# A change to a kernel

A Trainium2 kernel in raw Bass. Each change is traced through the code before it is run; then its result is given, and at the end why.

## The inputs

From the reference program:

~~~python
D_MODEL = 1024
BATCH = 1
SEQ = 512
DEPTH = 2
DEC_BATCH = 8
DEC_SEQ = 16
PAST_LEN = 256
CHUNK = 64
N_EVEN = (DEPTH + 1) // 2
N_ODD = DEPTH // 2
RMS_EPS = 1e-6
LN_EPS = 1e-5
CONF_DIM = 512
CONF_WIDTH = 31
SSD_HEADS = 8
SSD_HEAD_DIM = 64
SSD_DIM = SSD_HEADS * SSD_HEAD_DIM
SSD_STATE = 128
SSD_GROUPS = 2
SSD_CONV = 4
SSD_XBC = SSD_DIM + 2 * SSD_GROUPS * SSD_STATE
SSD_CHUNK = CHUNK
EV_PROJ = 2 * CONF_DIM + SSD_DIM + SSD_XBC + SSD_HEADS
EV_MIX = CONF_DIM + SSD_DIM
SC_DIM = 512
SC_WIDTH = 3
FOX_HEADS = 8
FOX_HEAD_DIM = 64
FOX_DIM = FOX_HEADS * FOX_HEAD_DIM
Q_BLOCK = 128
OD_PROJ = 3 * SC_DIM + 3 * FOX_DIM + FOX_HEADS
OD_MIX = SC_DIM + FOX_DIM
MEM_TOKENS = 256
MEM_HEADS = 4
MEM_HEAD_DIM = 128
MEM_DIM = MEM_HEADS * MEM_HEAD_DIM
FFN_DIM = -(-8 * D_MODEL // (3 * 256)) * 256
kernel_name = 'hybrid_stream_encoder_step'
~~~

The reference program's inputs, by name, type and shape:

~~~text
x_prompt: float32 [1, 512, 1024]
x_sample: float32 [8, 16, 1024]
state_conf_conv: float32 [1, 8, 30, 512]
state_ssd_conv: float32 [1, 8, 3, 1024]
state_ssd: float32 [1, 8, 8, 64, 128]
state_sconv: float32 [1, 8, 2, 512]
cache_fox_k: float32 [1, 8, 256, 8, 64]
cache_fox_v: float32 [1, 8, 256, 8, 64]
cache_fox_logf: float32 [1, 8, 256, 8]
cache_mem_k: float32 [2, 8, 256, 4, 128]
cache_mem_v: float32 [2, 8, 256, 4, 128]
mem_prompt: float32 [1, 256, 1024]
norm_mix_g: float32 [2, 1024]
norm_cross_g: float32 [2, 1024]
norm_mem_g: float32 [2, 1024]
norm_ffn_g: float32 [2, 1024]
ev_w_in: float32 [1, 1024, 2568]
ev_w_out: float32 [1, 1024, 1024]
conf_dw_w: float32 [1, 31, 512]
conf_dw_b: float32 [1, 512]
conf_ln_g: float32 [1, 512]
conf_ln_b: float32 [1, 512]
ssd_conv_w: float32 [1, 4, 1024]
ssd_conv_b: float32 [1, 1024]
ssd_dt_bias: float32 [1, 8]
ssd_a_log: float32 [1, 8]
ssd_d: float32 [1, 8]
ssd_norm_g: float32 [1, 512]
od_w_in: float32 [1, 1024, 3080]
od_w_out: float32 [1, 1024, 1024]
sconv_w: float32 [1, 3, 512]
fox_q_norm_g: float32 [1, 64]
fox_k_norm_g: float32 [1, 64]
fox_f_bias: float32 [1, 8]
xa_wq: float32 [2, 1024, 512]
xa_wk: float32 [2, 1024, 512]
xa_wv: float32 [2, 1024, 512]
xa_wo: float32 [2, 512, 1024]
xa_q_norm_g: float32 [2, 128]
xa_k_norm_g: float32 [2, 128]
ffn_w1: float32 [2, 1024, 2816]
ffn_w3: float32 [2, 1024, 2816]
ffn_w2: float32 [2, 2816, 1024]
~~~

## The kernel

This version passes the check below. Parts that the changes do not touch are left out, as marked.

~~~python
from contextlib import ExitStack
import numpy as np
import concourse.bass as bass
from concourse import mybir
F32 = mybir.dt.float32
F32R = mybir.dt.float32r
BF16 = mybir.dt.bfloat16
ALU = mybir.AluOpType
ACT = mybir.ActivationFunctionType
AX_X = mybir.AxisListType.X
P = 128
D = 1024
KD = D // P
SEQ, REQ, STEP = 512, 8, 16
NS = REQ * STEP
T = SEQ + NS
# ... lines 17 to 19 left out
PASSES = (4, 5, 5, 4, 4)
PLAIN = PASSES[0]
GK = max(PASSES)
CONF, CW = 512, 31
XBC, XW = 1024, 4
SC, SW = 512, 3
NH = 8
HD = 64
MH, MT = 4, 256
CPROMPT, CREQ = CW - 1 + SEQ, CW - 1 + STEP
CONF_ROW = CPROMPT + REQ * CREQ
XPROMPT, XREQ = XW - 1 + SEQ, XW - 1 + STEP
XBC_ROW = XPROMPT + REQ * XREQ
# ... lines 33 to 38 left out
RING = 4
WCH = 2048
# ... lines 41 to 50 left out
PAR = {}
# ... lines 52 to 65 left out
TILE0 = {k: v[0] for k, v in TILE.items() if k != "_"}
APPLIED, NORM, _a, _m = {}, [], 0, 0
# ... lines 68 to 74 left out
    APPLIED[_n] = _a
# ... lines 76 to 86 left out
        elif _n not in ADDS:
# ... lines 88 to 93 left out
CHUNKS, CHUNK, PIECE0 = [], {}, {"_": 0}
def _chunks(name, count, width, ends):
    CHUNK[name] = len(CHUNKS)
# ... lines 97 to 112 left out
USE = {_u: _i for _i, _u in enumerate(USES)}
# ... lines 114 to 146 left out
def xbc_tile(j):
    return TILE0["xbc"] + j
def fv_tile(c):
    return TILE0["fva"] + c if c < NCH - 1 else TILE0["fvb"]
def z_tile(j):
    return TILE0["z" + "ab"[j // 2]] + j % 2
FQK = [0, 4, 1, 5, 2, 6, 3, 7]
FOX = [("prompt", j, qt) for j in range(NH // 2) for qt in reversed(range(4))]
# ... lines 155 to 164 left out
NX = 10
# ... lines 166 to 169 left out
def build(nc, dram):
    ctx = ExitStack()
    with ctx:
        def sb(name, shape):
            return ctx.enter_context(nc.sbuf_tensor(name, shape, F32))
        def sem(name):
            return ctx.enter_context(nc.semaphore(name))
        const = sb("const", [P, CONST["_"]])
        par = sb("par", [P, PAR["_"]])
        def cst(name, rows=P):
            o, n = CONST[name]
            return const[0:rows, o:o + n]
        def cstb(name, rows=P):
            return cst(name, rows).bitcast(BF16)
# ... lines 184 to 189 stand in the diff
        ring = sb("ring", [P, RING, WCH])
        work = sb("work", [P, 4, T])
        sq = work[:, 0:2, :]
        with nc.sbuf_tensor("rstd_split", [P, 2, T], F32R) as rstd_r:
            pass
        rstd = sb("rstd", [P, 2, T])
        tmp = work[:, 2:4, :]
# ... lines 197 to 208 left out
        ARENA = 24064
        with nc.sbuf_tensor("front", [P, KD * T + ARENA], F32) as front:
# ... lines 211 to 223 left out
        def overlay(name, at, *shape):
            with ExitStack() as over:
                if at:
                    over.enter_context(nc.sbuf_tensor(name + "_room", [P, at], F32))
                return over.enter_context(nc.sbuf_tensor(name, [P, *shape], F32R))
# ... lines 229 to 231 left out
        od_rows_r = overlay("od_rows", ODD, 8 * T)
        od_w = overlay("od_weights", OD_W, 2, KD, P)
        fox_hi = overlay("fox_high", FQK_AT, 4, T)
        fox_low = overlay("fox_low", FV_AT + NCH * 512, 2, T)
        fv_hi = overlay("fv_high", FV_HI, KD, 512)
        ev_lo = overlay("ev_low", 0, KD, T)
# ... lines 238 to 243 stand in the diff
        with nc.sbuf_tensor("front_r", [P, KD * T + ARENA], F32R) as front_r:
            def split_rows(at, *shape):
                n = int(np.prod(shape))
                return front_r[:, KD * T + at:KD * T + at + n].rearrange("p (s k t) -> p s k t", s=shape[0], k=shape[1])
        hs = ctx.enter_context(nc.sbuf_tensor("h_split", [P, 2, KD, T], F32R))
        ctx.enter_context(nc.sbuf_tensor("rows_room", [P, GS_AT - 2 * KD * T], F32R))
        gs = ctx.enter_context(nc.sbuf_tensor("g_split", [P, 2, GK, T], F32R))
        ws = ctx.enter_context(nc.sbuf_tensor("w_split", [P, 2, 2, KD * P], F32R))
# ... lines 252 to 266 left out
        aglu = r(4, CONF_ROW)
        xbcp = r(KD, XBC_ROW)
        scan_room = r.at
        zs = r(4, T)
        memx = arena[:, scan_room:scan_room + KD * MT].rearrange("p (k m) -> p k m", k=KD)
        acc = r(4, T)
# ... lines 273 to 357 left out
        def fv_piece(i):
            half = slice(4 * (i % 2), 4 * (i % 2) + 4)
            src = ring[:, (CHUNK["fv"] + i // 2) % RING, :].rearrange("p (k n) -> p k n", k=KD)[:, half]
            return src, fv_hi[:, half, i // 2 * 256:(i // 2 + 1) * 256], fv_low(i // 2)[:, half]
        def evout_piece(i):
            at = (CHUNK["evout"] + i // 2) % RING
# ... lines 364 to 369 stand in the diff
                       for w in (ring, ring_r))
            return src, od_w[:, i % 2], lo
        gate = [work[:, 2, :], work[:, 3, :]]
# ... lines 373 to 375 left out
        FLOG_ROWS = 64 + 32 + NH
# ... lines 377 to 385 left out
        G = [ctx.enter_context(nc.psum_tensor(f"G{i}", [P, 1024], F32)) for i in range(2)]
# ... lines 387 to 389 left out
        HT = T // 2
        GF = [G[i][:, 512 - HT:512 + HT] for i in range(2)]
# ... lines 392 to 408 left out
        od_rows_hi, od_rows, od_high, od_split = map(sem, ("od_rows_hi", "od_rows", "od_high", "od_split"))
        op_high, op_low, sum_ready, up_done = map(sem, ("op_high", "op_low", "sum_ready", "up_done"))
        row_norm, row_sum, row_diff, row_high, row_low = map(
            sem, ("row_norm", "row_sum", "row_diff", "row_high", "row_low"))
        a_read, b_read, copied, c11_read, c12_read, c22_ready, g_left = map(
# ... lines 414 to 419 stand in the diff
        wo_high, wo_split = sem("wo_high"), sem("wo_split")
        rtok_done, fv_high_done, fv_split, wf_ready = map(sem, ("rtok_done", "fv_high_done", "fv_split", "wf_ready"))
        h_hi, q_eps, silu = map(sem, ("h_hi", "q_eps", "silu"))
        ones_in, const_in, par_in, mem_in, pads_in = map(
            sem, ("ones_in", "const_in", "par_in", "mem_in", "pads_in"))
        x_in = [sem(f"x_in{i}") for i in range(KD // 2)]
        chunk_in = [sem(f"chunk_in{i}") for i in range(RING)]
        tile_done = sem("tile_done")
        read = [sem(f"read{i}") for i in range(2)]
# ... lines 429 to 433 left out
        added = sem("added")
        stat_read, rstd_ready = sem("stat_read"), sem("rstd_ready")
# ... lines 436 to 442 stand in the diff
        scan_x, scan_b, scan_l, scan_e, scan_y, scan_s, scan_run = map(
            sem, ("scan_x", "scan_b", "scan_l", "scan_e", "scan_y", "scan_s", "scan_run"))
        btok_ready, lm_ready, ee_ready, run_off = map(sem, ("btok_ready", "lm_ready", "ee_ready", "run_off"))
        xdt_ready, xdte_ready, pm_ready, y_read, state_ready = map(
            sem, ("xdt_ready", "xdte_ready", "pm_ready", "y_read", "state_ready"))
        skip_ready, crun_ready, run_decayed, run_state, run_added = map(
# ... lines 449 to 451 left out
        fox_done, fox_neg, fox_exp, fox_norm = map(sem, ("fox_done", "fox_neg", "fox_exp", "fox_norm"))
        turn_done, turn_read, value_done, value_read = map(
            sem, ("turn_done", "turn_read", "value_done", "value_read"))
        neg_ready, prob_ready, qblk_ready = map(sem, ("neg_ready", "prob_ready", "qblk_ready"))
# ... lines 456 to 458 left out
        sc_out = sem("sc_out")
        y_out, last_done, last_read = map(sem, ("y_out", "last_done", "last_read"))
# ... lines 461 to 469 stand in the diff
            eng.wait_ge(read[n % 2], n // 2 + 1)
        def padded(buf, j, pad, prompt, req, off):
            a = buf[:, j, off:off + SEQ]
            b = buf[:, j, prompt:prompt + REQ * req].rearrange("p (r t) -> p r t", r=REQ)
            return a, b[:, :, off:off + STEP]
        def piece(name, u, s):
# ... lines 476 to 481 left out
            parts = [split_weights(name, s, part).rearrange("p (k n) -> p k n", k=KD) for part in range(2)]
# ... lines 483 to 508 left out
        def up_operand(l, f, i):
            if f < PLAIN:
                w = ring[:, CHUNK[f"up{l}", f] % RING, :].rearrange("p (k n) -> p k n", k=KD)
                hi, lo = (ws[:, i, part, :].rearrange("p (k n) -> p k n", k=KD) for part in range(2))
# ... lines 513 to 544 left out
        def runs(ap):
            return ap.rearrange("p (r t) -> p r t", r=REQ)
        @block.sync
        def _(sp):
# ... lines 549 to 551 left out
            def load(c, idx, free):
                array, _, width, _ = CHUNKS[c]
# ... lines 554 to 567 left out
            sp.dma_start(const[:, EARLY:], dram["const"][:, EARLY:]).then_inc(const_in, 16)
            def short_conv_states():
                sp.wait_ge(sc_in, 16 * 4)
                for j in range(4):
                    read_wait(sp, TILE0["cgu"] + 2 * j + 1)
                    sp.dma_start(dram["o_sc_p"][:, j], cgu[:, j, SEQ:SEQ + SW - 1]).then_inc(sc_out, 16)
                    sp.dma_start(dram["o_sc_s"][:, j], cgu[:, j, SPROMPT:].rearrange(
                        "p (r t) -> p r t", r=REQ)[:, :, STEP:]).then_inc(sc_out, 16)
            for c in range(2, len(CHUNKS)):
                if c == CHUNK["fqk"]:
# ... lines 578 to 583 stand in the diff
                    sp.dma_start(dram["o_y"][:, j, 0:HT], x[:, j, 0:HT]).then_inc(y_out, 16)
                sp.wait_ge(down_read, LAYERS * DOWNS - KD + j + 1)
                at = HT if j == KD - 1 else 0
                sp.dma_start(dram["o_y"][:, j, at:T], x[:, j, at:T]).then_inc(y_out, 16)
            sp.wait_ge(y_out, 16 * (KD + 1))
        @block.gpsimd
        def _(pool):
            stores = [0]
            def store(dst, src, early=False):
                pool.dma_start(dst, src).then_inc(early_outs if early else outs, 16)
                stores[0] += not early
# ... lines 595 to 597 left out
            for j in range(4):
                pool.dma_start(aglu[:, j, CPROMPT:].rearrange("p (r t) -> p r t", r=REQ)[:, :, 0:CW - 1],
                               dram["conf_state"][:, j]).then_inc(pads_in, 16)
            for j in range(KD):
                pool.dma_start(xbcp[:, j, XPROMPT:].rearrange("p (r t) -> p r t", r=REQ)[:, :, 0:XW - 1],
                               dram["xbc_state"][:, j]).then_inc(pads_in, 16)
            def memory_keys(l):
                for i in range(l * MH, (l + 1) * MH):
                    key = mkT[:, l, i % MH, :]
                    pool.wait_ge(rstd_ready, i + (3 if l else 2))
                    nc.gpsimd.tensor_tensor(key, key, rstd[:, (i + (0 if l else 1)) % 2, 0:MT], ALU.mult).then_inc(pool_self, 1)
# ... lines 609 to 632 stand in the diff
            read_wait(pool, TILE0["mv1"])
            read_wait(pool, TILE0["mv1"] + 1)
            store(dram["o_mv"], mv[:, :, :, :])
            pool.wait_ge(state_ready, NCH - 1)
            store(dram["o_ssd_p"], hT)
            for i in range(2, 8):
                pool.wait_ge(ev_high, i - 1)
                src, hi, lo = evout_piece(i)
                nc.gpsimd.tensor_tensor(lo, src, hi.bitcast(F32), ALU.subtract).then_inc(ev_split, 1)
# ... lines 642 to 653 left out
            def output_low(l, i):
                pool.wait_ge(wo_high, 4 * l + i + 1)
                src, hi, lo = wo_chunk(l, i)
# ... lines 657 to 681 left out
            def low_part(q):
                pool.wait_ge(high, PIECE0["cgu"] + q + 1)
                name, u, s = PIECES1[q]
                src, hi, lo = piece(name, u, s)
# ... lines 686 to 743 left out
        def _(pe):
            nsq, nready, nstat = [0], [0], [0]
            nS, nQ = [0, 0], [0, 0]
            def mm(out, lhsT, rhs, start, stop, **kw):
                return nc.tensor.matmul(out, lhsT, rhs, start=start, stop=stop, **kw)
            def chunk(c):
                pe.wait_ge(chunk_in[c % RING], 16 * (c // RING + 1))
                return c % RING
            def begin(n, before=None):
                pe.wait_ge(read[n % 2], n // 2 if before is None else before)
                return G[n % 2]
            def project(n, wslot, col, KT, rhs, cols=256, width=T, normed=None, halfway=None, scaled=None):
                out = begin(n)
                wide = min(512, width)
                for k in range(KT):
                    if normed is not None:
                        pe.wait_ge(applied, normed + k)
                    if scaled is not None:
                        pe.wait_ge(scaled, k + 1)
                    w = ring[:, wslot, k * cols + col:k * cols + col + P]
                    first, last = k == 0, k == KT - 1
                    m = mm(out[:, 0:wide], w, rhs(k)[:, 0:wide], first, last)
                    if width > 512:
                        m = mm(out[:, 512:width], w, rhs(k)[:, 512:width], first, last)
                    if halfway is not None and k == KT // 2 - 1:
                        m.then_inc(halfway, 1)
                m.then_inc(tile_done, 1)
            def split_product(n, slot, p, KT, rhs, weights="up", before=None, normed=None, start=0, stop=True):
# ... lines 772 to 775 left out
                for k in range(KT):
                    if normed is not None:
                        pe.wait_ge(applied, normed + k)
                    for wpart, xpart in ((0, 0), (0, 1), (1, 0)):
                        w = split_weights(weights, slot, wpart)[:, k * P:(k + 1) * P]
                        for f in range(2):
                            fr = slice(f * HT, (f + 1) * HT)
# ... lines 783 to 786 left out
            def rows(buf):
                return lambda k: buf[:, k, :]
# ... lines 789 to 811 left out
            def projections(name, tiles, KT, rhs, cols=256, after=None, norm=None):
                normed = APPLIED[norm] - KD + 1 if norm else None
                for n in range(tiles):
                    if n % 2 == 0:
                        s = chunk(CHUNK[name] + n // 2)
                    project(TILE0[name] + n, s, n % 2 * P, KT, rhs, cols=cols, normed=None if n else normed)
                    if after:
                        after(n)
            def residual_stat(name, width=T):
                pe.wait_ge(added, ADDED0[name] + KD - 2)
# ... lines 822 to 835 stand in the diff
                read_wait(pe, n_parts)
                pe.wait_ge(const_in, 16)
                mm(out[0:NH, 0:512], cst("d8"), parts[:, 0:512], True, True)
                mm(out[0:NH, 512:T], cst("d8"), parts[:, 512:T], True, True).then_inc(tile_done, 1)
            def frame_major(n, lhs, sa, sc, beside):
# ... lines 841 to 853 left out
            def memory_keys(l):
                for n in range(4):
                    if n % 2 == 0:
                        s = chunk(CHUNK[f"mk{l}"] + n // 2)
                    project(TILE0[f"mk{l}"] + n, s, n % 2 * P, KD, lambda k: memh[:, l, k, :], width=MT,
                            normed=1 if l and n == 0 else None, scaled=mem_scaled if l == 0 and n == 0 else None)
                    if l == 0 and n == 1:
                        total = rstd[:, nstat[0] % 2, :]
                        last = sq[:, 1, :]
# ... lines 863 to 866 left out
                        for m2 in range(2):
                            fr = slice(m2 * P, (m2 + 1) * P)
# ... lines 869 to 878 left out
            def memory_values(l):
                sa, sc = chunk(CHUNK[f"mv{l}"]), chunk(CHUNK[f"mv{l}"] + 1)
                beside = [{}, {}] if l else [{2: lambda: key_stat(0, 2), 5: lambda: key_stat(0, 3)},
                                             {5: lambda: residual_stat("x")}]
                for m2 in range(2):
                    frame_major(TILE0[f"mv{l}"] + m2, lambda k: memh[:, l, k, m2 * P:(m2 + 1) * P], sa, sc, beside[m2])
            def conv_stat(adds):
                pe.wait_ge(conv_added, adds)
# ... lines 887 to 901 stand in the diff
            out = begin(n)
            pe.wait_ge(const_in, 16)
            pe.wait_ge(de_ready, 1)
            for v in range(2):
                for c in range(NCH):
                    at = (v * NCH + c) * NH
# ... lines 908 to 916 stand in the diff
                fr = slice(c * P, (c + 1) * P)
                pe.wait_ge(btok_ready, c)
                for j in range(4):
                    m = nc.tensor.transpose(scan_X[:, j * P:(j + 1) * P], xbcc[:, j, fr], ident)
# ... lines 921 to 945 left out
            def scan_outputs(c):
                fr, b = slice(c * P, (c + 1) * P), c % 2
# ... lines 948 to 1441 left out
        def _(act):
            nsq, nsum, nstat, nself = [0], [0], [0], [0]
            def A(*a, **k):
                return nc.scalar.activation(*a, **k)
# ... lines 1446 to 1473 left out
            def evacuate(dst, n, func=ACT.Copy, width=T, out=G):
                tile_wait(act, n)
                A(dst, out[n % 2][:, 0:width], func).then_inc(read[n % 2], 1)
# ... lines 1477 to 1494 left out
            def high_part(name, u, s, done, count, i=0):
# ... lines 1496 to 1499 left out
                src, hi, _ = piece(name, u, s)
# ... lines 1501 to 1507 left out
            def operand_high(l, f, i):
# ... lines 1509 to 1513 left out
                src, hi, _ = up_operand(l, f, i)
                A(hi, src, ACT.Copy).then_inc(op_high, 1)
            def down_high(l, p, j):
# ... lines 1517 to 1519 left out
                src, hi, _ = piece(name, j, j % 2)
# ... lines 1521 to 1526 left out
            def memory_scales():
# ... lines 1528 to 1531 left out
                A(r, QF[:, 0:MT], ACT.Ln, scale=1.0 / D, bias=small[:, 0:1]).then_inc(stat_read, 1)
                act.wait_ge(stat_read, nstat[0])
                own(A(mem_eps, r, ACT.Exp))
                A(r, r, ACT.Exp, scale=-0.5).then_inc(rstd_ready, 1)
            def memory_values(l, m2):
                if l:
                    evacuate(mv[:, l, m2, :], TILE0[f"mv{l}"] + m2, width=512)
                    return
# ... lines 1540 to 1547 stand in the diff
                n, key = TILE0["mk0"] + j, mkT[:, 0, j, :]
                evacuate(key, n, width=MT)
                if j == 1:
                    memory_scales()
                read_wait(act, n)
                square(key, MT)
                if j == 2:
                    inv_std(1, 1.0 / P, 5, MT)
            for j in range(1, 4):
                inv_std(1, 1.0 / P, 5, MT)
# ... lines 1558 to 1586 stand in the diff
            A(dtb[:, 2, :], dtb[:, 2, :], ACT.Ln, bias=small[0:NH, 2:3]).then_inc(dt_log, 1)
# ... lines 1588 to 1614 stand in the diff
            tile_wait(act, n)
# ... lines 1616 to 1621 stand in the diff
            act.wait_ge(h_free, 1)
            for k in range(4):
                act.wait_ge(applied, APPLIED["var"] - 3 + k)
                A(h[:, k, :], acc[:, k, :], ACT.Silu, scale=pr("lng", k), bias=pr("lnb", k)).then_inc(mixed, 1)
            z_gate(3)
            log_exp_table()
            act.wait_ge(early_outs, 16 * EARLY_OUTS)
            act.wait_ge(outs, 16 * CONV_OUTS)
            RUN = NCH - 1
            def chunk_squares(c):
                fr = slice(c * P, (c + 1) * P)
# ... lines 1633 to 1665 left out
            def evout_high(i):
                c = CHUNK["evout"] + i // 2
                if i >= 4:
                    tile_wait(act, TILE0["evout"] + i - 2)
                act.wait_ge(chunk_in[c % RING], 16 * (c // RING + 1))
                src, hi, _ = evout_piece(i)
# ... lines 1672 to 1679 left out
            def cross_and_ffn(l):
                act.wait_ge(outs, 16 * (ODD_OUTS if l else SCAN_OUTS))
                first = NX * l
# ... lines 1683 to 1925 left out
        def _(dve):
# ... lines 1927 to 1967 left out
            def low_row(out, j, gain, rows):
                dve.wait_ge(h_hi, rows + j + 1)
                hi, lo = (out[part][j] if isinstance(out, list) else out[:, part, j, :] for part in range(2))
# ... lines 1971 to 1973 left out
            def low_part(name, u, s, i=0):
                dve.wait_ge(high, i * (2 * RING) + (PIECE0[name] + 2 * u + s + 1))
                src, hi, lo = piece(name, u, s)
# ... lines 1977 to 2002 left out
            for k in range(KD):
                v.scalar_tensor_tensor(out=memh[:, 1, k, :], in0=memx[:, k, :], scalar=pr("mem1", k),
                                       in1=rstd[:, 0, 0:MT], op0=ALU.mult, op1=ALU.mult).then_inc(applied, 1)
            add_key_eps(2)
            add_key_eps(3)
            nnorm[0] += 5
            for i in range(KD // 2):
# ... lines 2010 to 2016 stand in the diff
                tile_wait(dve, n)
                v.tensor_scalar(dtb[:, 1, :], G[n % 2][0:NH, 0:T], pr("dtb", 0, NH), None, ALU.add)\
                    .then_inc(read[n % 2], 1)
                read_wait(dve, n)
                v.scalar_tensor_tensor(out=dtb[:, 2, :], in0=dtb[:, 1, :], scalar=-1.0, in1=dtb[:, 1, :],
                                       op0=ALU.mult, op1=ALU.max).then_inc(dt_abs, 1)
            def subtract_mean():
                m = nnorm[0]
                dve.wait_ge(rstd_ready, m + 1)
                for k in range(4):
                    v.tensor_tensor(acc[:, k, :], acc[:, k, :], rstd[:, m % 2, :], ALU.subtract)\
                        .then_inc(applied, 1)
                nnorm[0] += 1
# ... lines 2030 to 2046 stand in the diff
            for j in range(4):
                n = TILE0["glu"] + 2 * j
# ... lines 2049 to 2061 stand in the diff
                dve.wait_ge(mk_applied, NORM[m - 2][1])
                for k in range(1, 4):
                    ready(k)
# ... lines 2065 to 2071 stand in the diff
                dve.wait_ge(const_in, 16)
                v.tensor_copy(hot[:, 0:NH], cst("d8"))
                v.tensor_scalar(hot[:, NH:2 * NH], cst("d8"), -1.0, None, ALU.mult)
# ... lines 2075 to 2099 left out
            for j in range(KD):
                if j == 3:
                    subtract_mean()
                if j == 4:
# ... lines 2104 to 2122 stand in the diff
            for k in range(4):
                v.tensor_tensor(acc[:, k, :], acc[:, k, :], rstd[:, m % 2, :], ALU.mult).then_inc(applied, 1)
            nnorm[0] += 1
            read_wait(dve, TILE0["tok"])
            dve.wait_ge(early_outs, 16 * EARLY_OUTS)
            dve.wait_ge(outs, 16 * CONV_OUTS)
# ... lines 2129 to 2146 left out
            def scan_results(c):
                fr, b = slice(c * P, (c + 1) * P), c % 2
# ... lines 2149 to 2195 left out
            def cross_and_ffn(l):
# ... lines 2197 to 2403 left out
                def down_low(p, j):
                    name = f"down{l}{p}"
                    dve.wait_ge(high, PIECE0[name] + j + 1)
                    src, hi, lo = piece(name, j, j % 2)
                    v.tensor_tensor(lo, src, hi.bitcast(F32), ALU.subtract).then_inc(split, 1)
                for p, n in enumerate(PASSES):
# ... lines 2410 to 2414 left out
                    last = p == len(PASSES) - 1
# ... lines 2416 to 2439 left out
            def run_state_sums(step):
                g = 4 * (step // 2) + step % 2
                rows = h0T[:, g:g + 3:2, :]
# ... lines 2443 to 2449 left out
            def evout_rows(j):
                if j == 0:
                    dve.wait_ge(ev_used, 2)
                    evout_low_rows(range(4, 6))
                    tile_wait(dve, TILE0["evout"] + 1)
                    evout_low_rows(range(6, KD))
                query_row(0, "evout", j)
# ... lines 2457 to 2462 stand in the diff
            cross_and_ffn(0)
            m = nnorm[0]
            odd_std, odd_var = rstd[:, m % 2, :], rstd[:, (m + 1) % 2, :]
            nnorm[0] += 1
            def fv_low_part(i):
                dve.wait_ge(fv_high_done, i + 1)
                src, hi, lo = fv_piece(i)
                v.tensor_tensor(lo, src, hi.bitcast(F32), ALU.subtract).then_inc(fv_split, 1)
# ... lines 2471 to 2713 left out
    par = np.zeros((P, PAR["_"]), f32)
# ... lines 2715 to 2725 left out
    put("cw", taps(a["conf_dw_w"][0]))
# ... lines 2727 to 2729 left out
    put("xw", taps(a["ssd_conv_w"][0]))
# ... lines 2731 to 2788 left out
    dram = {k[3:]: nc.dram_tensor(k, v.shape, F32, kind="ExternalInput").ap() for k, v in arrays.items()}
    for k, s in out_shapes.items():
        dram[k] = nc.dram_tensor(k, s, F32, kind="ExternalOutput").ap()
# ... lines 2792 to 2813 left out
~~~

## The check

Each version is built for the chip and then run in the instruction-level simulator with its race detector on. The run must end, and the outputs must be finite and agree with the reference within bounds. A version can fail by a data race, a semaphore race, a deadlock, NaN or inf, wrong values, a read of memory that it has not written, or a refusal by the build. The simulator fills memory that was never written with NaN and refuses most reads of bytes that still belong to an earlier tile.

## Change 1, to the kernel above

~~~diff
--- before.py
+++ after.py
@@ -184,6 +184,8 @@
         def pr(name, i=0, rows=P):
             o = PAR[name][0] + i
             return par[0:rows, o:o + 1]
+        with nc.sbuf_tensor("resid_split", [P, KD, T], F32R) as x_hi:
+            pass
         x = sb("resid", [P, KD, T])
         with nc.sbuf_tensor("ring_split", [P, RING, WCH], F32R) as ring_r:
             pass
@@ -238,6 +240,13 @@
         EV_AT = 4 * CONF_ROW + KD * XBC_ROW
         ev_hi = overlay("ev_high", KD * T + EV_AT, KD, T)
         ev_w = overlay("ev_weights", KD * T + ARENA - 2 * KD * P, 2, KD, P)
+        ZS_AT = 4 * CONF_ROW + KD * XBC_ROW
+        XBCC_AT = ZS_AT + 8 * T
+        SPARE_AT = XBCC_AT + 2 * KD * MT
+        assert SPARE_AT + KD * P <= XBCC_AT + KD * T
+        in_w = overlay("in_weights", KD * T + ZS_AT, 2, KD, P)
+        in_w_spare = overlay("in_weights_spare", KD * T + SPARE_AT, KD, P)
+        in_w_last = overlay("in_weights_last", KD * T + REQ * 512, KD, P)
         rows7 = overlay("ffn_rows", 0, PRODUCTS, 2, 4, T // 2)
         raw7 = front[:, 0:GS_AT].rearrange("p (o s k t) -> p o s k t", o=PRODUCTS, s=2, k=4)
         raw14 = front[:, 0:GS_AT].rearrange("p (o k t) -> p o k t", o=2 * PRODUCTS, k=4)
@@ -364,6 +373,18 @@
             src, lo = (w[:, at, :].rearrange("p (k n) -> p k n", k=KD)[:, :, i % 2 * P:(i % 2 + 1) * P]
                        for w in (ring, ring_r))
             return src, ev_w[:, i % 2], lo
+        EVEN = [("glu", i) for i in range(1, 8)] + [("xbc", i) for i in range(8)] + [("z", i) for i in range(4)]
+        def even_piece(q):
+            name, i = EVEN[q]
+            at = (CHUNK[name] + i // 2) % RING
+            src, lo = (w[:, at, :].rearrange("p (k n) -> p k n", k=KD)[:, :, i % 2 * P:(i % 2 + 1) * P]
+                       for w in (ring, ring_r))
+            hi = {("z", 2): in_w_spare[:, :, :], ("z", 3): in_w_last[:, :, :]}.get((name, i), in_w[:, i % 2])
+            return src, hi, lo
+        def even_tile(q):
+            name, i = EVEN[q]
+            return z_tile(i) if name == "z" else TILE0[name] + i
+        XBC0, Z0 = EVEN.index(("xbc", 0)), EVEN.index(("z", 0))
         def odout_piece(i):
             at = (CHUNK["odout"] + i // 2) % RING
             src, lo = (w[:, at, :].rearrange("p (k n) -> p k n", k=KD)[:, :, i % 2 * P:(i % 2 + 1) * P]
@@ -414,6 +435,8 @@
             sem, ("a_read", "b_read", "copied", "c11_read", "c12_read", "c22_ready", "g_left"))
         g_raw, g_high, g_ready, down_done, down_read = map(
             sem, ("g_raw", "g_high", "g_ready", "down_done", "down_read"))
+        in_rows_hi, in_rows_half, in_rows, in_high, in_low, in_split, first_tap, x_back = map(
+            sem, ("in_rows_hi", "in_rows_half", "in_rows", "in_high", "in_low", "in_split", "first_tap", "x_back"))
         ev_rows_hi, ev_used, ev_rows, ev_high, ev_split = map(
             sem, ("ev_rows_hi", "ev_used", "ev_rows", "ev_high", "ev_split"))
         mem_scaled, mem_tok, mem_key_eps = map(sem, ("mem_scaled", "mem_tok", "mem_key_eps"))
@@ -436,7 +459,7 @@
         applied = sem("applied")
         mk_applied, pool_self = sem("mk_applied"), sem("pool_self")
         small_ready, outs = sem("small_ready"), sem("outs")
-        conv, xconv, xbc_done = sem("conv"), sem("xconv"), sem("xbc_done")
+        conv, xfirst, xconv, xbc_done = map(sem, ("conv", "xfirst", "xconv", "xbc_done"))
         mixed, conv_added, h_free, early_outs = map(sem, ("mixed", "conv_added", "h_free", "early_outs"))
         dt_abs, dt_log, cs_ready, de_ready = map(sem, ("dt_abs", "dt_log", "cs_ready", "de_ready"))
         state_in, gated, gn_squared, gn_added = map(sem, ("state_in", "gated", "gn_squared", "gn_added"))
@@ -461,9 +484,11 @@
         sc_in, flog_in, f_abs, f_log, f_ready, gbc = map(
             sem, ("sc_in", "flog_in", "f_abs", "f_log", "f_ready", "gbc"))
         block = ctx.enter_context(nc.Block())
-        EARLY_OUTS, CONV_OUTS = 8 + 2, 14
+        EARLY_OUTS, CONV_OUTS = 8 + 6, 10
         SCAN_OUTS = CONV_OUTS + 2 + 2
         ODD_OUTS = SCAN_OUTS + 3
+        TAPS = [(j, w, i) for j in range(4) for w in range(1, CW) for i in range(2)]
+        TAP = {tap: at for at, tap in enumerate(TAPS)}
         def tile_wait(eng, n):
             eng.wait_ge(tile_done, n + 1)
         def read_wait(eng, n):
@@ -578,6 +603,10 @@
                     short_conv_states()
                 idx = CHUNKS[c][1]
                 load(c, slice(idx, idx + 1), slot_free(c))
+                if c == CHUNK["evout"] + 3:
+                    tile_wait(sp, z_tile(3))
+                    for k in range(0, KD, 2):
+                        sp.dma_start(x[:, k:k + 2, :], dram["x"][:, k:k + 2, :]).then_inc(x_back, 16)
             for j in range(KD):
                 if j == KD - 1:
                     sp.wait_ge(last_read, 1)
@@ -609,24 +638,36 @@
                     pool.wait_ge(pool_self, i + 1)
                     nc.gpsimd.tensor_scalar(key, key, pr(f"xk{l}"), 1.0, ALU.mult, ALU.mult)\
                         .then_inc(mk_applied, 1)
+            def even_low(q):
+                pool.wait_ge(in_high, q + 1)
+                src, hi, lo = even_piece(q)
+                nc.gpsimd.tensor_tensor(lo, src, hi.bitcast(F32), ALU.subtract).then_inc(in_split, 1)
             memory_keys(0)
             pool.wait_ge(pads_in, 16 * 12)
+            even_low(2)
             for j in range(4):
+                for q in ((3,), (4, 5), (6,), ())[j]:
+                    even_low(q)
                 read_wait(pool, TILE0["glu"] + 2 * j + 1)
                 store(dram["o_conf_p"][:, j], aglu[:, j, SEQ:SEQ + CW - 1], early=True)
                 store(dram["o_conf_s"][:, j], aglu[:, j, CPROMPT:].rearrange(
                     "p (r t) -> p r t", r=REQ)[:, :, STEP:], early=True)
             memory_keys(1)
+            even_low(XBC0)
+            even_low(XBC0 + 1)
             for j in range(KD):
                 if j == 6:
                     pool.wait_ge(early_outs, 16 * EARLY_OUTS)
-                    pool.wait_ge(conv, 8 * CW)
+                    pool.wait_ge(conv, len(TAPS))
                     pool.wait_ge(xbc_done, 1)
                     pool.dma_start(h0T, dram["ssd_state"]).then_inc(state_in, 16)
                 read_wait(pool, xbc_tile(j))
-                store(dram["o_xbc_p"][:, j], xbcp[:, j, SEQ:SEQ + XW - 1], early=j == 0)
+                store(dram["o_xbc_p"][:, j], xbcp[:, j, SEQ:SEQ + XW - 1], early=j <= 2)
                 store(dram["o_xbc_s"][:, j], xbcp[:, j, XPROMPT:].rearrange(
-                    "p (r t) -> p r t", r=REQ)[:, :, STEP:], early=j == 0)
+                    "p (r t) -> p r t", r=REQ)[:, :, STEP:], early=j <= 2)
+                even_low(XBC0 + j + 2)
+            for i in range(2, 4):
+                even_low(Z0 + i)
             stores_landed()
             pool.wait_ge(mk_applied, LAYERS * MH)
             store(dram["o_mk"], mkT[:, :, :, :])
@@ -822,14 +863,35 @@
                 nready[0] += KD - 1
                 stat(0, 2, ones, width, src=rstd[:, nstat[0] % 2, :])
                 stat(1, 2, ones, width)
-            def narrow(n, wname, rows_of):
+            def narrow(n, wname, *parts):
                 out = begin(n)
                 pe.wait_ge(par_in if wname == "wdt" else wf_ready, 16 if wname == "wdt" else 1)
+                steps = [(rows_of, k) for rows_of in parts for k in range(KD)]
+                for at, (rows_of, k) in enumerate(steps):
+                    q, o = k % 4, PAR[wname][0] + k * NH
+                    first, last = at < 4, at >= len(steps) - 4
+                    rows, w = slice(32 * q, 32 * q + 32), par[:, o:o + 32]
+                    mm(out[rows, 0:512], w, rows_of[:, k, 0:512], first, last, tile_position=(0, 32 * q))
+                    m = mm(out[rows, 512:T], w, rows_of[:, k, 512:T], first, last, tile_position=(0, 32 * q))
+                m.then_inc(tile_done, 1)
+            def even_split(q):
+                n = even_tile(q)
+                begin(n)
+                out = GF[n % 2]
+                if q < 2:
+                    pe.wait_ge(in_low, q + 1)
+                else:
+                    pe.wait_ge(in_split, q - 1)
+                _, w_hi, w_lo = even_piece(q)
                 for k in range(KD):
-                    q, o = k % 4, PAR[wname][0] + k * NH
-                    rows, w = slice(32 * q, 32 * q + 32), par[:, o:o + 32]
-                    mm(out[rows, 0:512], w, rows_of[:, k, 0:512], k < 4, k >= 4, tile_position=(0, 32 * q))
-                    m = mm(out[rows, 512:T], w, rows_of[:, k, 512:T], k < 4, k >= 4, tile_position=(0, 32 * q))
+                    if q == 0:
+                        pe.wait_ge(in_rows, k + 1)
+                    for part, (w, rhs) in enumerate(((w_hi, x_hi), (w_hi, ev_lo), (w_lo, x_hi))):
+                        for f in range(2):
+                            fr = slice(f * HT, (f + 1) * HT)
+                            m = mm(out[:, fr], w[:, k, :], rhs[:, k, fr], k + part == 0, k == KD - 1 and part == 2)
+                    if q == len(EVEN) - 1 and k == KD // 2 - 1:
+                        m.then_inc(h_free, 1)
                 m.then_inc(tile_done, 1)
             def narrow_sum(n, n_parts, parts):
                 out = begin(n)
@@ -887,15 +949,19 @@
                 stat(0, 1, ones, src=rstd[:, nstat[0] % 2, :])
             memory_keys(0)
             memory_values(0)
-            projections("glu", 8, KD, rows(h), norm="mix0")
-            narrow(TILE0["dtp"], "wdt", h)
+            project(TILE0["glu"], chunk(CHUNK["glu"]), 0, KD, rows(h), normed=APPLIED["mix0"] - KD + 1, halfway=in_rows_half)
+            for q in range(XBC0):
+                even_split(q)
+            narrow(TILE0["dtp"], "wdt", x_hi[:, :, :].bitcast(F32), ev_lo[:, :, :].bitcast(F32))
             memory_keys(1)
             narrow_sum(TILE0["dt"], TILE0["dtp"], dt_parts)
             memory_values(1)
-            projections("xbc", 8, KD, rows(h), after=lambda n: n == 5 and conv_stat(3))
-            s = chunk(CHUNK["z"])
+            for n in range(8):
+                even_split(XBC0 + n)
+                if n == 5:
+                    conv_stat(3)
             for n in range(2):
-                project(z_tile(n), s, n % 2 * P, KD, rows(h))
+                even_split(Z0 + n)
             nready[0] += 4
             conv_stat(6)
             n = TILE0["tok"]
@@ -908,9 +974,8 @@
                     nc.tensor.transpose(out[:, at:at + NH], dtb[:, 1 + v, c * P:(c + 1) * P], ident[0:NH, 0:NH])
             mm(out[:, 512:512 + NSEG * NH], ones[0:NH, :], cdiag[:, :, :].rearrange("p a b -> p (a b)"), True, True)\
                 .then_inc(tile_done, 1)
-            s = chunk(CHUNK["z"] + 1)
             for n in range(2, 4):
-                project(z_tile(n), s, n % 2 * P, KD, rows(h), halfway=h_free if n == 3 else None)
+                even_split(Z0 + n)
             RUN, CSK = NCH - 1, 64 + NH
             hotb, selb = cstb("hotb", CSK), cstb("selb", CSK)
             def scan_ahead(c):
@@ -1540,8 +1605,9 @@
                 n = TILE0["mv0"] + m2
                 tile_wait(act, n)
                 A(mv[:, 0, m2, :], G[n % 2][:, 0:512], ACT.Copy, scale=mem_rtok[:, m2:m2 + 1]).then_inc(read[n % 2], 1)
-            def memory(l):
+            def memory(l, beside):
                 head_norms(lambda j: mkT[:, l, j, :], TILE0[f"mk{l}"], 4, 1.0 / P, MT)
+                beside()
                 for m2 in range(2):
                     memory_values(l, m2)
             for j in range(4):
@@ -1558,29 +1624,72 @@
             for k in range(KD):
                 act.wait_ge(x_in[k // 2], 16)
                 square(x[:, k, :])
+            def even_high(q):
+                name, i = EVEN[q]
+                c = CHUNK[name] + i // 2
+                act.wait_ge(chunk_in[c % RING], 16 * (c // RING + 1))
+                if (name, i) == ("z", 3):
+                    act.wait_ge(xconv, 2 * (XW - 1) * 3)
+                    act.wait_ge(early_outs, 16 * EARLY_OUTS)
+                elif q >= 2 and (name, i) != ("z", 2):
+                    tile_wait(act, even_tile(q - 2))
+                src, hi, _ = even_piece(q)
+                A(hi, src, ACT.Copy).then_inc(in_high, 1)
+            def conv_first(j):
+                n = TILE0["glu"] + 2 * j + 1
+                act.wait_ge(par_in, 16)
+                act.wait_ge(small_ready, 3)
+                act.wait_ge(pads_in, 16 * 12)
+                read_wait(act, n)
+                prompt, requests = padded(aglu, j, 0, CPROMPT, CREQ, 0)
+                A(acc[:, j, 0:SEQ], prompt, ACT.Identity, scale=pr("cw", j * CW), bias=pr("cb", j))
+                A(runs(acc[:, j, SEQ:T]), requests, ACT.Identity, scale=pr("cw", j * CW), bias=pr("cb", j))\
+                    .then_inc(first_tap, 1)
             memory_values(0, 0)
+            act.wait_ge(applied, APPLIED["mem"])
+            even_high(0)
             residual_inv_std(2)
             memory_values(0, 1)
+            for k in range(KD):
+                act.wait_ge(applied, APPLIED["mem"] + k + 1)
+                A(x_hi[:, k, :], h[:, k, :], ACT.Copy).then_inc(in_rows_hi, 1)
+            even_high(1)
             t0 = TILE0["glu"]
             for j in range(4):
                 if j >= 2:
                     read_wait(act, t0 + 2 * (j - 2) + 1)
-                evacuate(tmp[:, j % 2, :], t0 + 2 * j, ACT.Sigmoid)
+                evacuate(tmp[:, j % 2, :], t0 + 2 * j, ACT.Sigmoid, out=GF if j else G)
+                for q in ((2,), (3, 4), (5, 6), ())[j]:
+                    even_high(q)
+                if j < 3:
+                    conv_first(j)
             act.wait_ge(par_in, 16)
             evacuate(dt_parts, TILE0["dtp"])
+            conv_first(3)
             log_exp_table()
-            memory(1)
+            memory(1, lambda: [even_high(XBC0 + i) for i in range(2)])
             def xbc_rows(j):
                 n = xbc_tile(j)
                 tile_wait(act, n)
                 a, b = padded(xbcp, j, XW - 1, XPROMPT, XREQ, XW - 1)
-                A(a, G[n % 2][:, 0:SEQ], ACT.Copy)
-                A(b, runs(G[n % 2][:, SEQ:T]), ACT.Copy).then_inc(read[n % 2], 1)
+                A(a, GF[n % 2][:, 0:SEQ], ACT.Copy)
+                A(b, runs(GF[n % 2][:, SEQ:T]), ACT.Copy).then_inc(read[n % 2], 1)
+                even_high(XBC0 + j + 2)
+            def xbc_first(j):
+                read_wait(act, xbc_tile(j))
+                if j >= 2:
+                    act.wait_ge(xbc_done, j - 1)
+                prompt, requests = padded(xbcp, j, 0, XPROMPT, XREQ, 0)
+                tap, bias = pr("xw", j * XW), pr("xb", j)
+                A(tmp[:, j % 2, 0:SEQ], prompt, ACT.Identity, scale=tap, bias=bias)
+                A(runs(tmp[:, j % 2, SEQ:T]), requests, ACT.Identity, scale=tap, bias=bias).then_inc(xfirst, 1)
             def xbc_silu(j):
-                act.wait_ge(xconv, 2 * XW * (j + 1))
+                act.wait_ge(xconv, 2 * (XW - 1) * (j + 1))
                 A(xbcc[:, j, :], tmp[:, j % 2, :], ACT.Silu).then_inc(xbc_done, 1)
             def z_gate(j):
-                evacuate(zs[:, j, :], z_tile(j), ACT.Silu)
+                evacuate(zs[:, j, :], z_tile(j), ACT.Silu, out=GF)
+                if j < 2:
+                    even_high(Z0 + j + 2)
             act.wait_ge(dt_abs, 1)
             own(A(dtb[:, 2, :], dtb[:, 2, :], ACT.Exp, scale=-1.0))
             A(small[0:NH, 3:4], pr("alog", 0, NH), ACT.Exp)
@@ -1588,27 +1697,34 @@
             act.wait_ge(applied, APPLIED["mem"])
             for j in range(6):
                 xbc_rows(j)
+                if j < 2:
+                    xbc_first(j)
             for j in range(2):
                 xbc_silu(j)
+                xbc_first(j + 2)
             r = sums(1)
             A(r, QF[:, 0:T], ACT.Copy).then_inc(stat_read, 1)
             act.wait_ge(stat_read, nstat[0])
             A(r, r, ACT.Copy, scale=1.0 / CONF).then_inc(rstd_ready, 1)
             xbc_silu(2)
+            xbc_first(4)
             xbc_rows(6)
             act.wait_ge(applied, APPLIED["mean"])
             for k in range(4):
                 square(acc[:, k, :])
             xbc_silu(3)
+            xbc_first(5)
             xbc_rows(7)
             z_gate(0)
             xbc_silu(4)
+            xbc_first(6)
             log_exp_table()
             act.wait_ge(cs_ready, 1)
             A(dtb[:, 2, :], dtb[:, 2, :], ACT.Exp, scale=-1.0).then_inc(de_ready, 1)
             nc.scalar.preload_act_table_set("silu_and_others")
             z_gate(1)
             xbc_silu(5)
+            xbc_first(7)
             log_exp_table()
             inv_std(1, 1.0 / CONF, eps=1)
             n = TILE0["tok"]
@@ -1616,6 +1732,7 @@
             A(toks[:, :, :, :].rearrange("p a b c -> p (a b c)"), G[n % 2][:, 0:2 * NCH * NH], ACT.Copy)
             A(decay[:, :, :].rearrange("p a b -> p (a b)"), G[n % 2][:, 512:512 + NSEG * NH], ACT.Exp)\
                 .then_inc(read[n % 2], 1)
+            tile_wait(act, z_tile(2))
             for j in range(6, KD):
                 xbc_silu(j)
             z_gate(2)
@@ -2010,7 +2127,24 @@
                 dve.wait_ge(x_in[i], 16)
             for j in range(KD):
                 add_square("x", j)
+            def even_low(q):
+                dve.wait_ge(in_high, q + 1)
+                src, hi, lo = even_piece(q)
+                v.tensor_tensor(lo, src, hi.bitcast(F32), ALU.subtract).then_inc(in_low, 1)
+            def in_row_low(k):
+                dve.wait_ge(in_rows_hi, k + 1)
+                if k < KD // 2:
+                    dve.wait_ge(in_rows_half, 1)
+                else:
+                    tile_wait(dve, TILE0["glu"])
+                v.tensor_tensor(ev_lo[:, k, :], h[:, k, :], x_hi[:, k, :].bitcast(F32), ALU.subtract).then_inc(in_rows, 1)
+            even_low(0)
             norm_x("mix0")
+            for k in range(KD // 2):
+                in_row_low(k)
+            even_low(1)
+            for k in range(KD // 2, KD):
+                in_row_low(k)
             nnorm[0] += 4
             def step_sizes():
                 n = TILE0["dt"]
@@ -2030,17 +2164,15 @@
             taps_done = [0]
             def conv_taps(count):
                 for at in range(taps_done[0], taps_done[0] + count):
-                    j, w, i = at // (2 * CW), at % (2 * CW) // 2, at % 2
+                    j, w, i = TAPS[at]
                     out = (acc[:, j, 0:SEQ], runs(acc[:, j, SEQ:T]))[i]
                     src = padded(aglu, j, 0, CPROMPT, CREQ, w)[i]
-                    tap = pr("cw", j * CW + w)
-                    if w == 0:
-                        ins = v.tensor_scalar(out, src, tap, pr("cb", j), ALU.mult, ALU.add)
+                    if w == 1:
+                        dve.wait_ge(first_tap, j + 1)
                     else:
-                        dve.wait_ge(conv, at - 1)
-                        ins = v.scalar_tensor_tensor(out=out, in0=src, scalar=tap, in1=out,
-                                                     op0=ALU.mult, op1=ALU.add)
-                    ins.then_inc(conv, 1)
+                        dve.wait_ge(conv, TAP[j, w - 1, i] + 1)
+                    v.scalar_tensor_tensor(out=out, in0=src, scalar=pr("cw", j * CW + w), in1=out,
+                                           op0=ALU.mult, op1=ALU.add).then_inc(conv, 1)
                 taps_done[0] += count
             dve.wait_ge(pads_in, 16 * 12)
             dve.wait_ge(small_ready, 3)
@@ -2049,13 +2181,13 @@
                 read_wait(dve, n)
                 tile_wait(dve, n + 1)
                 a, b = padded(aglu, j, CW - 1, CPROMPT, CREQ, CW - 1)
-                v.tensor_tensor(a, tmp[:, j % 2, 0:SEQ], G[(n + 1) % 2][:, 0:SEQ], ALU.mult)
-                v.tensor_tensor(b, runs(tmp[:, j % 2, SEQ:T]), runs(G[(n + 1) % 2][:, SEQ:T]), ALU.mult)\
+                v.tensor_tensor(a, tmp[:, j % 2, 0:SEQ], GF[(n + 1) % 2][:, 0:SEQ], ALU.mult)
+                v.tensor_tensor(b, runs(tmp[:, j % 2, SEQ:T]), runs(GF[(n + 1) % 2][:, SEQ:T]), ALU.mult)\
                     .then_inc(read[(n + 1) % 2], 1)
                 read_wait(dve, n + 1)
-                conv_taps(32 if j < 3 else 44)
+                conv_taps(28)
             step_sizes()
-            conv_taps(8 * CW - taps_done[0])
+            conv_taps(len(TAPS) - taps_done[0])
             def conv_sum(first, ready, part):
                 m = nnorm[0]
                 total = rstd[:, m % 2, :]
@@ -2065,7 +2197,7 @@
                     if k > 1:
                         dve.wait_ge(conv_added, first + k - 1)
                     v.tensor_tensor(total, part(0) if k == 1 else total, part(k), ALU.add).then_inc(conv_added, 1)
-            conv_sum(0, lambda k: dve.wait_ge(conv, 8 * CW), lambda k: acc[:, k, :])
+            conv_sum(0, lambda k: dve.wait_ge(conv, len(TAPS)), lambda k: acc[:, k, :])
             one = cst("ones", NH)[:, 0:1]
             def decay_sums():
                 dve.wait_ge(ones_in, 16)
@@ -2104,19 +2236,15 @@
                     decay_sums()
                     conv_sum(3, lambda k: dve.wait_ge(sq_ready, 24 + k + 1), lambda k: sq[:, k % 2, :])
                 read_wait(dve, xbc_tile(j))
-                if j >= 2:
-                    dve.wait_ge(xbc_done, j - 1)
+                dve.wait_ge(xfirst, j + 1)
                 out = (tmp[:, j % 2, 0:SEQ], runs(tmp[:, j % 2, SEQ:T]))
-                for w in range(XW):
+                for w in range(1, XW):
                     for i in range(2):
                         src = padded(xbcp, j, 0, XPROMPT, XREQ, w)[i]
-                        if w == 0:
-                            ins = v.tensor_scalar(out[i], src, pr("xw", j * XW), pr("xb", j), ALU.mult, ALU.add)
-                        else:
+                        if w > 1:
                             dve.wait_ge(xconv, done - 1)
-                            ins = v.scalar_tensor_tensor(out=out[i], in0=src, scalar=pr("xw", j * XW + w),
-                                                         in1=out[i], op0=ALU.mult, op1=ALU.add)
-                        ins.then_inc(xconv, 1)
+                        v.scalar_tensor_tensor(out=out[i], in0=src, scalar=pr("xw", j * XW + w),
+                                               in1=out[i], op0=ALU.mult, op1=ALU.add).then_inc(xconv, 1)
                         done += 1
             m = nnorm[0]
             dve.wait_ge(rstd_ready, m + 1)
@@ -2457,6 +2585,7 @@
                 if 2 <= j < 6:
                     run_state_sums(j - 2)
             n = TILE0["evout"]
+            dve.wait_ge(x_back, 16 * 4)
             dve.wait_ge(ev_used, 1)
             evout_low_rows(range(4))
             add_residual("evout", evout_rows, tmp[:, 0, :], GF, {i: G[(n + i) % 2][:, 0:T] for i in range(2)})
~~~

### Trace

1. Hunks in order.
- `x_hi`: an F32R alias over `x`.
- `in_w`, `in_w_spare`, `in_w_last`: F32R overlays in `front` at arena offsets `ZS_AT`, `SPARE_AT`, `REQ * 512`.
- `EVEN`: 19 pieces (glu 1-7 as q=0..6, xbc q=7..14, z q=15..18); `even_piece`, `even_tile`.
- Eight new semaphores, plus `xfirst`; `EARLY_OUTS` 14, `CONV_OUTS` 10; `TAPS` has 4·30·2 = 240 entries.
- SP reloads `x` after `z_tile(3)`, incrementing `x_back`.
- Pool: `even_low` for q=2..18; xbc stores are early for j ≤ 2.
- PE: `narrow` takes several parts; `even_split` writes `GF`; glu tile 0 stays a plain `project`.
- ACT: `even_high`, `conv_first`, `xbc_first`, the `x_hi` copies, reads from `GF`.
- DVE: `even_low(0,1)`, `in_row_low` into `ev_lo`, first taps removed, wait on `x_back`.

2. Layout. `CONF_ROW` = 542 + 8·46 = 910, `XBC_ROW` = 515 + 8·19 = 667, so `ZS_AT` = 3640 + 5336 = 8976. `zs` spans 8976..11536 and `acc` 11536..14096. `in_w` spans 8976..11024: slot 0 lies on `zs[0]`, `zs[1]` (row 1 ends at 10256), slot 1 (10000..11024) on `zs[1..3]`. `memx` also spans 8976..11024. `XBCC_AT` = 14096, `SPARE_AT` = 18192, and 19216 ≤ 19216 satisfies the assert. `in_w_last` spans 4096..5120, inside `xbcp` rows 0 to 2 (3640, 4307, 4974..5641). All are aliases, so no space is added.

3. Is `memx` dead before `in_w` is written? `even_high(0)` follows `act.wait_ge(applied, APPLIED["mem"])`, and the `memh[:, 1]` loop that reads `memx` increments `applied`. That wait closes it.

4. Is `x` dead before `x_hi[k]` is written? ACT waits `applied >= APPLIED["mem"] + k + 1`, the k-th row of `norm_x("mix0")`, which reads `x[k]` after `add_square`. ACT's own `square(x[k])` precedes `residual_inv_std(2)`, on which those rows depend. Earlier Pool readers of `x` would be in lines 595-597, left out.

5. `ev_lo` overwrites `h`. PE reads `h[0..3]` until `halfway` fires at k = 3; `in_row_low` waits `in_rows_half` for k < 4 and the glu tile for k ≥ 4. ACT's read of `h[k]` is covered by `in_rows_hi >= k + 1`. PE waits `in_rows >= k + 1` at q = 0. At the end `h_free` fires at q = 18, k = 3, after every read of `ev_lo[0..3]`, before ACT's Silu writes `h[0..3]`.

6. Piece counts. ACT issues `even_high` for q = 0, 1, 2, 3-4, 5-6, 7-8, then 9..16 from `xbc_rows(0..7)`, 17 and 18 from `z_gate(0,1)`: ascending, so `in_high = q + 1`. Pool runs q = 2, 3, 4, 5, 6, 7, 8, 9..16, 17, 18; `in_split` after q is q − 1, which is PE's wait. DVE gives `in_low` 1 and 2 for q = 0, 1.

7. Slot reuse of `in_w`. q=0 (glu1) uses slot 1, q=1 slot 0; q waits `even_tile(q - 2)`, always the same parity: xbc0 (slot 0) waits glu6, xbc1 waits glu7, z0 waits xbc6, z1 waits xbc7. The tile waits behind `in_low` (q = 0, 1) or `in_split`, so DVE's or Pool's read of the old `hi` is also past.

8. Does `z_gate` overwrite live weights? `z_gate(0)` writes `zs[0]`, within slot 0, after tile z0. `z_gate(1)` writes `zs[1]` after tile z1, which follows z0 on PE. z2 and z3 use the spare and last overlays, so no weight in `zs` is read again.

9. `in_w_last` over `xbcp[0..2]`: readers are DVE taps (`xconv >= 18` = rows 0-2 at 6 each), `xbc_first(0..2)` (behind `xfirst`, hence those taps), and six Pool stores. `early_outs` totals 8 + 6 = 14, all issued by j = 2, and the wait is for the full 16·14. Later stores number 5·2 = 10 = `CONV_OUTS`. `in_w_spare` falls in `xbcc` rows 6-7 if `xbcc` starts at `XBCC_AT` (6·640 = 3840 ≤ 4096); `tile_wait(act, z_tile(2))` precedes `xbc_silu(6)`. `xbcc` and `dt_parts` placements are left out.

10. Deadlock, glu phase. ACT j=0: evacuate glu0, `even_high(2)` waits glu1, which needs `in_low` 1 and `in_rows` 8, both DVE work needing only `in_rows_hi` and tile glu0. `conv_first(0)` waits DVE's product on glu1, which needs evacuate glu0. j=1: `even_high(4)` waits glu3, needing Pool q=2 and the read of glu1. j=2: `even_high(6)` waits glu5, needing Pool q=4, behind the read of glu1 only; `begin(glu5)` needs DVE's j=1 product, behind 28 taps needing `first_tap` 1, given. DVE's taps 0..111 touch j=0 (60) and j=1 (tap 60 needs `first_tap` 2, issued after j=2's product; ACT gave it in trip j=1). `conv_first(3)` precedes `memory(1)`, so the last taps proceed. Pool's `memory_keys(1)` needs `rstd_ready` from `head_norms`, ahead of `even_high(7,8)`; PE's xbc0 comes after `memory_values(1)`. No cycle appears.

11. Deadlock, xbc phase. `xbc_rows(j)` then `even_high(XBC0+j+2)` waits tile xbc j, already done. Pool stores j, then lows q = 9 + j. At j = 6 Pool waits `conv` 240 and `xbc_done` 1; neither needs a tile beyond xbc5. z0 needs Pool's q=15, after the read of xbc6; ACT reaches `xbc_rows(6)` after the mean statistic, which PE computes after xbc5. DVE j=3 needs `xfirst` 4, given before `sums(1)`. `z_tile(3)` needs `even_high(18)` from `z_gate(1)`, before the tok wait.

12. `tmp` and `acc`. `xbc_first(j)` waits `xbc_done >= j - 1`, the Silu of row j−2. For j = 0, 1 the last readers are DVE's glu products, ordered through later tiles' `begin`. Taps: `TAP[j, w-1, i] + 1` equals `at - 1` in the new numbering. In `xconv`, w=2, i=0 has done = 6j + 2 and waits 6j + 1, the w=1, i=0 instruction. `conv_first` reads `aglu` after `read_wait`, `pads_in` and `small_ready`.

13. PSUM. `GF` columns 192..832; f=0 ends at 512, f=1 starts there: one bank each, start flag per bank. In `narrow`, steps 0-3 start four quadrants, 12-15 stop them. Its fp32 reads of F32R aliases rest on builder behaviour not printed; the Trainium skill does not say. Each ring half is overwritten in place by `lo` only after its `hi` copy; `slot_free` is left out.

14. `x` reload: waits `z_tile(3)`, the last `x_hi` reader; DVE waits the full 64. SP waits there after the evout+3 load, whose slot already waits for the same `tile_done` count, 35, so this wait delays no later load.

15. No printed line yields a fault. The riskiest new access is ACT's write of `in_w_last` over `xbcp`, closed by `xconv >= 18` and `early_outs >= 16 * EARLY_OUTS`. Residual risk lies in the unseen `slot_free` and arena placements. The forecast is a pass.

Verdict before the run: it passes the check (chance of passing: 66 in 100).

### Result

The version passed the check.

## Why change 1 passed

A near version read memory that it had not written, or went out of bounds:

~~~text
RuntimeError: Attempt to read data for sbuf tensor resid (id: 9) accessed memory that's potentially conflicting with
  - resid_split (line 187, 
~~~

From that version to this one:

~~~diff
--- before.py
+++ after.py
@@ -953,5 +953,5 @@
             for q in range(XBC0):
                 even_split(q)
-            narrow(TILE0["dtp"], "wdt", x, h)
+            narrow(TILE0["dtp"], "wdt", x_hi[:, :, :].bitcast(F32), ev_lo[:, :, :].bitcast(F32))
             memory_keys(1)
             narrow_sum(TILE0["dt"], TILE0["dtp"], dt_parts)
~~~

The change puts two names on the same bytes: `x_hi` (`resid_split`, F32R) aliases `x` (`resid`), and `ev_lo` lies over `h`, as the waits in `in_row_low` imply. After ACT runs `A(x_hi[:, k, :], h[:, k, :], ACT.Copy)` for all eight rows, those bytes were last written as `resid_split`. The deciding rule comes from the message and the simulator: most reads of bytes that still belong to another tensor name are refused, this one included.

The easiest place to break it is the `dtp` projection, which needs fp32 operands. The near version passed `narrow(TILE0["dtp"], "wdt", x, h)`, so PE read `x[:, k, 0:512]` as `resid` after the `x_hi` writes; the message names that pair, `resid` against `resid_split`. The passing line reads `x_hi[:, :, :].bitcast(F32), ev_lo[:, :, :].bitcast(F32)`, keeping the writer's name and changing only the dtype. It is ordered because `even_split(0)` waited `in_rows` up to 8 earlier on PE. `h` would likely have been refused next (not run).

`x` becomes readable again because SP rewrites it under its own name after `tile_wait(sp, z_tile(3))`, and DVE waits `x_back` for 16 * 4 before `add_residual("evout", ...)`. Both versions address the same bytes, so the near version's refusal likely concerns the checker alone; no chip run is shown.

The trace in hindsight. Steps 5, 9 and 14 closed the ordering risks, but the line that separates pass from failure got only step 13's open doubt about F32R aliases; the name rule was not stated. The pass settles that doubt for the simulator.

Step 10 is false in saying that `in_low` 1 and `in_rows` 8 need "only `in_rows_hi` and tile glu0": DVE's `even_low(0)` waits `in_high` 1, and rows 4 to 7 stand behind `even_low(1)`, which waits `in_high` 2. ACT gives both before its glu loop, so the step's conclusion of no cycle stands. Steps 4, 9, 13 and 14 rested on left-out lines (early Pool code, `xbcc`, `dt_parts`, `slot_free`); the run shows no fault there.

To carry over. When a change overlays a new tensor name on a live buffer, list every later read of those bytes and check that it uses the name that last wrote them (a `bitcast` of the alias where another dtype is needed), or that the old name is rewritten first.
